# A change to a kernel

A Trainium2 kernel in raw Bass. Each change is traced through the code before it is run; then its result is given, and at the end why.

## The inputs

From the reference program:

~~~python
D_MODEL = 1024
BATCH = 1
SEQ = 1024
DEPTH = 1
DEC_BATCH = 8
DEC_SEQ = 8
PAST_LEN = 1024
PAGE_SIZE = 128
N_HEADS = 8
HEAD_DIM = 64
V_DIM = 2 * HEAD_DIM
QK_WIDTH = N_HEADS * 2 * HEAD_DIM
ATTN_WIDTH = N_HEADS * V_DIM
POOL_WINDOWS = (2, 4, 8, 16)
N_POOL_GROUPS = len(POOL_WINDOWS)
POOL_WIDTH = 1024
POOL_GROUP = POOL_WIDTH // N_POOL_GROUPS
POOL_BUF = max(POOL_WINDOWS) - 1
D_FF = 2816
CONV_W = 3
FFN_BUF = CONV_W - 1
Q_BLOCK = 128
EPS = 1e-6
NEG = -1e30
IN_WIDTH = 2 * QK_WIDTH + ATTN_WIDTH + POOL_WIDTH + 2 * D_MODEL
SPLITS = (QK_WIDTH, 2 * QK_WIDTH, 2 * QK_WIDTH + ATTN_WIDTH,
          2 * QK_WIDTH + ATTN_WIDTH + POOL_WIDTH,
          2 * QK_WIDTH + ATTN_WIDTH + POOL_WIDTH + D_MODEL)
kernel_name = "diffattn_pool_gated_hybrid_step"
~~~

The reference program's inputs, by name, type and shape:

~~~text
x_prompt: float32 [1, 1024, 1024]
x_sample: float32 [8, 8, 1024]
cache_k: float32 [1, 80, 128, 8, 128]
cache_v: float32 [1, 80, 128, 8, 128]
state_pool: float32 [1, 8, 15, 1024]
state_ffn_conv: float32 [1, 8, 2, 5632]
page_table: int32 [8, 8]
norm_mix: float32 [1, 1024]
w_in: float32 [1, 1024, 6144]
q_norm: float32 [1, 2, 64]
k_norm: float32 [1, 2, 64]
lambda_q1: float32 [1, 64]
lambda_k1: float32 [1, 64]
lambda_q2: float32 [1, 64]
lambda_k2: float32 [1, 64]
head_norm: float32 [1, 8, 128]
w_pool: float32 [1, 4, 256, 256]
pool_scale: float32 [1, 4, 256]
w_attn_branch: float32 [1, 1024, 1024]
w_pool_branch: float32 [1, 1024, 1024]
w_out: float32 [1, 1024, 1024]
norm_ffn: float32 [1, 1024]
w_up: float32 [1, 1024, 5632]
conv_w: float32 [1, 3, 5632]
conv_b: float32 [1, 5632]
w_down: float32 [1, 2816, 1024]
~~~

## The kernel

This version passes the check below. Parts that the changes do not touch are left out, as marked.

~~~python
from contextlib import ExitStack
import concourse.bass as bass
from concourse import mybir
F32 = mybir.dt.float32
F32R = mybir.dt.float32r
I32 = mybir.dt.int32
ALU = mybir.AluOpType
ACT = mybir.ActivationFunctionType
AX = mybir.AxisListType
P = 128
EPS = 1e-6
NEG = -1e30
# ... lines 13 to 19 left out
):
    D = x_prompt.shape[2]
    KT = D // P
    SEQ = x_prompt.shape[1]
    NB, NS = x_sample.shape[0], x_sample.shape[1]
    NSAMP = NB * NS
    TOK = SEQ + NSAMP
    QT = SEQ // P
    TT = QT + 1
    NH, VD = cache_k.shape[3], cache_k.shape[4]
    HD = VD // 2
    PAGE = cache_k.shape[2]
    NPG = page_table.shape[1]
# ... lines 33 to 43 left out
    def rows(t):
        return P if t < QT else NSAMP
# ... lines 46 to 74 left out
    ident = const("ident", [P, P])
# ... lines 76 to 78 left out
    qT_s = const("qT_s", [P, NH, NSAMP])
    kT_s = const("kT_s", [P, NH + 1, NSAMP])
# ... lines 81 to 87 left out
    row_max = const("row_max", [P, 2, 2])
# ... lines 89 to 105 left out
    raw = [r(f"raw{i}", [P, TT, 3 * VD]) for i in range(2)]
    qT = [r(f"qT{i}", [P, SEQ]) for i in range(2)]
    kT = [r(f"kT{i}", [P, SEQ]) for i in range(2)]
    e_at = r.at
    E = [r(f"E{i}", [P, 2, SEQ]) for i in range(2)]
    pt_at = r.at
    PTs = [r(f"PTs{i}", [P, 4 * P]) for i in range(2)]
    osb_at = r.at
    osb = r("osb", [P, QT // 2, VD])
    sq = r("sq", [P, 3, 2 * VD])
    PAIRS = KT - 1
    both = r("both", [P, PAIRS, 2 * NSAMP], F32R)
# ... lines 118 to 126 left out
    with ctx:
        PS = ctx.enter_context(nc.psum_tensor("PS", [P, 8, 512], F32))
        scores_ps = PS[:, 0:4, :].rearrange("p (c b) n -> p c (b n)", c=2)
        PJ, B_PT, B_O = 4, 6, 7
        def sem(name):
            return ctx.enter_context(nc.semaphore(name))
# ... lines 133 to 152 left out
        pj_full = sem("pj_full")
        pj_free = sem("pj_free")
        lower_copied = sem("lower_copied")
        sumsq_qk = sem("sumsq_qk")
# ... lines 157 to 164 stand in the diff
        p_ready = sem("p_ready")
        pt_full = sem("pt_full")
        pt_free = sem("pt_free")
        kv_st = [sem(f"kv_st{i}") for i in range(2)]
        o_st = [sem(f"o_st{i}") for i in range(2)]
        class Step:
            def __init__(self, eng, s):
                self.eng, self.s, self.n = eng, s, 0
            def __call__(self, ins):
                self.n = self.n + 1
                ins.then_inc(self.s, 1)
# ... lines 176 to 197 stand in the diff
                bank = 2 * (t % 2) + half
                if t >= 2:
                    e.wait_ge(lo_x, 2 * (t - 2) + half + 1)
                for j in range(4):
                    kt = 4 * half + j
                    ins = e.transpose(PS[:, bank, j * P:j * P + rows(t)],
                                      xt[t % 3][0:rows(t), kt * P:(kt + 1) * P],
                                      ident[0:rows(t), 0:rows(t)])
                ins.then_inc(tr_x, 1)
        def pe_project(e, n, slot, s, between, first=False):
            if s == 0 and not first:
                e.wait_ge(w_tail, n * 3 + 3)
            e.wait_ge(pj_free, n * TT + s + 1)
            bank = PJ + (slot + s) % 2
            for i in range(KT):
                kt = i
                if s == QT:
                    kt = 0 if i == 0 else KT - 1 if i == 1 else i - 1
                if i in between:
                    between[i]()
                if first and kt in (0, 3, 6):
                    e.wait_ge(w_tail, kt // 3 + 1)
                h3 = w_hi[slot][:, kt, :, :].rearrange("p a b -> p (a b)")
                l3 = w_lo[slot][:, kt, :, :].rearrange("p a b -> p (a b)")
                if s == QT and kt < PAIRS:
                    out = PS[:, bank, 0:3 * VD]
                    e.matmul(out, both[:, kt, :], h3, start=kt == 0, stop=False)
                    ins = e.matmul(out, both[:, kt, :], l3, start=False, stop=kt == PAIRS - 1)
                    continue
                a_hi = act_hi[:, kt, s * P:s * P + rows(s)]
                a_lo = act_lo[:, kt, s * P:s * P + rows(s)]
                out = PS[0:rows(s), bank, 0:3 * VD]
                e.matmul(out, a_hi, h3, start=kt == 0, stop=False)
# ... lines 231 to 326 stand in the diff
            for s in range(TT):
                if s + 1 < TT:
                    pe_norm_transposes(e, s + 1)
# ... lines 330 to 336 stand in the diff
            pe_head(e, NH - 2, 0, True)
            pe_head(e, NH - 1, 1, False)
        SPLITS = [(0, 3), (3, 6), (6, KT)]
        def act_split_w(e, m, slot, piece):
            a, b = SPLITS[piece]
            if isinstance(m, int) and m == 0:
                e.wait_ge(w0_ld[piece], 48)
            elif piece == 0:
                e.wait_ge(w_ld, m * 48)
            e.activation(w_hi[slot][:, a:b, :, :], w_raw[:, a:b, :, :], ACT.Copy).then_inc(w_head, 1)
        def act_evac_projection(e, n, slot, s, stored):
            if s == 0:
                e.wait_ge(kv_st[slot], stored * 64 + 1)
                e.wait_ge(pj_free, n * TT + 2)
# ... lines 351 to 425 stand in the diff
                         accum_out=sst[0:rows(t), t % 4, 0:1]).then_inc(sumsq_x, 1)
        def act_phase1(e):
            e.wait_ge(sst_set, 1)
            for t in range(3):
# ... lines 430 to 432 left out
                act_split_w(e, 0, 0, t)
            for t in range(TT):
                for half in range(2):
                    e.wait_ge(tr_x, 2 * t + half + 1)
                    if t == QT:
                        k0, k1 = 4 * half, min(4 * half + 4, PAIRS)
                        e.activation(both[:, k0:k1, 0:NSAMP], PS[:, 2 * (t % 2) + half, 0:(k1 - k0) * P]
                                     .rearrange("p (a b) -> p a b", b=P)[:, :, 0:NSAMP], ACT.Copy)
                    e.activation(act_hi[:, 4 * half:4 * half + 4, t * P:t * P + rows(t)],
                                 PS[:, 2 * (t % 2) + half, :].rearrange("p (a b) -> p a b", b=P)[:, :, 0:rows(t)],
                                 ACT.Copy).then_inc(hi_x, 1)
                if t + 3 < TT:
                    e.wait_ge(sumsq_x, t + 3)
                    act_sumsq_x(e, t + 3)
                if t >= 1:
                    act_evac_projection(e, 0, 0, t - 1, 0)
# ... lines 449 to 457 stand in the diff
                for slot in range(2):
                    act_head(e, i * 2 + slot, slot, True, True, i + slot)
            act_head(e, NH - 2, 0, True, False, NH // 2 - 1)
            act_head(e, NH - 1, 1, False, False, 0)
        def dve_normalize_x(e, t):
            e.wait_ge(rstd_x, t + 1)
            e.scalar_tensor_tensor(out=xt[t % 3][0:rows(t), :], in0=xt[t % 3][0:rows(t), :],
                                   scalar=rst[0:rows(t), t % 4, 0:1], in1=gain_x[0:rows(t), :],
                                   op0=ALU.mult, op1=ALU.mult).then_inc(xn_x, 1)
        def dve_tail_x(e, t):
            for half in range(2):
                e.wait_ge(hi_x, 2 * t + half + 1)
                src = PS[:, 2 * (t % 2) + half, :].rearrange("p (a b) -> p a b", b=P)[:, :, 0:rows(t)]
# ... lines 471 to 474 left out
                e.tensor_tensor(act_lo[:, 4 * half:4 * half + 4, t * P:t * P + rows(t)], src,
                                act_hi[:, 4 * half:4 * half + 4, t * P:t * P + rows(t)].bitcast(F32),
                                ALU.subtract).then_inc(lo_x, 1)
        def dve_add_upper(e, n, slot):
            e.wait_ge(lower_copied, n + 1)
            dst = raw[slot][0:NSAMP, QT, :]
            e.tensor_tensor(dst, dst, PS[NSAMP:2 * NSAMP, PJ + (slot + QT) % 2, 0:3 * VD], ALU.add).then_inc(pj_free, 1)
        def dve_sumsq_qk(e, step, n, slot, g):
            e.wait_ge(pj_free, n * TT + 3 * g + 3 + 2)
            src = raw[slot][:, 3 * g:3 * g + 3, 0:2 * VD]
            step(e.tensor_tensor(sq[:, :, :], src, src, ALU.mult))
            e.tensor_reduce(ss[:, 0:12].rearrange("p (t c) -> p t c", t=3),
                            sq[:, :, :].rearrange("p t (c d) -> p t c d", d=HD), AX.X, ALU.add).then_inc(sumsq_qk, 1)
        def dve_scale_qk(e, n, slot, g):
            e.wait_ge(rstd_qk, n * 3 + g + 1)
            src = raw[slot][:, 3 * g:3 * g + 3, 0:2 * VD].rearrange("p t (c d) -> p t c d", d=HD)
            e.tensor_tensor(src, src, rs[:, 0:12].rearrange("p (t c) -> p t c", t=3).unsqueeze(3)
# ... lines 492 to 501 stand in the diff
            n = (s + 1) * P
            b = s % 2
            step(e.reciprocal(rden[:, b, :], den[:, b, :]))
            e.tensor_scalar(E[b][:, 0, 0:n], E[b][:, 0, 0:n], rden[:, b, 0:1], None, ALU.mult)
            step(e.tensor_scalar(rden[:, b, 1:2], rden[:, b, 1:2], neglam[:, 0:1], None, ALU.mult))
            e.scalar_tensor_tensor(out=E[b][:, 0, 0:n], in0=E[b][:, 1, 0:n], scalar=rden[:, b, 1:2],
                                   in1=E[b][:, 0, 0:n], op0=ALU.mult, op1=ALU.add).then_inc(p_ready, 1)
        def dve_head(e, step, h, slot, proj):
            for s in range(TT):
# ... lines 511 to 518 left out
                if proj and s in (3, 6):
                    dve_sumsq_qk(e, step, h + 1, 1 - slot, s // 3 - 1)
                if proj and s in (4, 7):
                    dve_scale_qk(e, h + 1, 1 - slot, s // 3 - 1)
                if proj and s == QT:
                    dve_add_upper(e, h + 1, 1 - slot)
        DVE_HEAD = 4 * QT + 3
        def dve_phase1(e, step):
            e.memset(sst[:, :, :], 1.0).then_inc(sst_set, 1)
            for slot in range(2):
                step(e.memset(raw[slot][NSAMP:P, QT, :], 0.0))
# ... lines 530 to 544 left out
            e.tensor_reduce(lam_s[:, 0:2], lam_v[:, 0:2, :], AX.X, ALU.add).then_inc(lam_step, 1)
# ... lines 546 to 566 left out
        def pool_rstd(e, step, dst, src, width, n):
            step(e.tensor_tensor(dst, src, inv_n[n][:, 0:width], ALU.mult))
            step(e.tensor_tensor(dst, dst, eps_t[0:dst.shape[0], 0:width], ALU.add))
            return e.tensor_tensor(dst, dst, neghalf[0:dst.shape[0], 0:width], ALU.pow)
# ... lines 571 to 573 left out
        def pool_gain_qk(e, n, slot, g):
            e.wait_ge(scaled_qk, n * 3 + g + 1)
            part = raw[slot][:, 3 * g:3 * g + 3, 0:2 * VD]
            e.tensor_tensor(part, part, gain_qk[:, :].unsqueeze(1).to_broadcast([P, 3, 2 * VD]),
                            ALU.mult).then_inc(gained_qk, 1)
        def pool_split_w(e, m, slot, piece):
            a, b = SPLITS[piece]
            e.wait_ge(w_head, m * 3 + piece + 1)
            e.tensor_tensor(w_lo[slot][:, a:b, :, :], w_raw[:, a:b, :, :],
                            w_hi[slot][:, a:b, :, :].bitcast(F32), ALU.subtract).then_inc(w_tail, 1)
        def pool_head(e, step, h, slot, proj, split):
# ... lines 585 to 604 stand in the diff
            step(e.memset(eps_t[:, :], EPS))
            for n, tile in inv_n.items():
                step(e.memset(tile[:, :], 1.0 / n))
            e.affine_select(out=ident[:, :], in_=ident[:, :], compare_op=ALU.not_equal, fill=1.0, base=0,
                            pattern=[[-1, P]], channel_multiplier=1).then_inc(consts, 1)
            e.sem_inc(pj_free, 2)
            for s in (fm_free, fm_full):
                e.sem_inc(s, 2 + N_U)
            for s in (kv_st[0], kv_st[1], o_st[1], os_st[0], os_st[1], st_st, os_full, os_copied, pt_free,
                      exp_done, pts_copied):
# ... lines 615 to 618 left out
            step(e.memset(kT_s[:, NH, :], 0.0))
# ... lines 620 to 627 left out
        def pool_phase1(e, step):
            for t in range(TT):
                e.wait_ge(sumsq_x, t + 1)
                pool_rstd(e, step, rst[:, t % 4, 0:1], sst[:, t % 4, 0:1], 1, D).then_inc(rstd_x, 1)
                if t < 3:
                    pool_split_w(e, 0, 0, t)
# ... lines 634 to 638 left out
            pool_split_w(e, 1, 1, 0)
# ... lines 640 to 656 left out
        def sp_load_w(e, m):
            for x in range(3):
                e.dma_start(w_raw[:, :, x, :], w_in_v[:, :, bass.ds(m * VD + x * D, VD)]).then_inc(w_ld, 16)
        def sp_store_kv(e, h, slot):
            e.wait_ge(gained_qk, h * 3 + 3)
            for dst_p, dst_s, x in ((k_prompt, k_sample, 1), (v_prompt, v_sample, 2)):
                e.dma_start(dst_p[0, 0][:, bass.ds(h, 1), :].rearrange("(t p) a d -> p t (a d)", p=P),
                            raw[slot][:, 0:QT, x * VD:(x + 1) * VD]).then_inc(kv_st[slot], 16)
                e.dma_start(dst_s[0][:, :, bass.ds(h, 1), :].rearrange("b q a d -> (b q) (a d)"),
                            raw[slot][0:NSAMP, QT, x * VD:(x + 1) * VD]).then_inc(kv_st[slot], 16)
        def sp_load_x(e, t):
# ... lines 668 to 670 left out
            e.dma_start(xt[t % 3][0:rows(t), :], src).then_inc(x_ld[t % 3], 16)
# ... lines 672 to 711 left out
        HG = NH // 2
# ... lines 713 to 751 left out
        N_FP = 6
# ... lines 753 to 755 left out
        V_LAG = 11
        STEPS = NB * NPG + V_LAG
        places = [1, 3, 5] + [b * NPG + j for b in range(1, NB) for j in (0, 2, 4, 6)] + [NB * NPG, NB * NPG + 2]
# ... lines 759 to 763 left out
        def pe_chunk(e, p, between):
            n, c = divmod(p, NC)
            use = NH * TT + p
            if c == 0:
                e.wait_ge(fw_tail, n + 1)
            e.wait_ge(pj_free, use + 1)
            c0, cw = CHUNKS[c]
            for kt in range(KT):
                if kt in between:
                    between[kt]()
                for w, x, first, last in ((fw_hi, act_hi, True, False), (fw_hi, act_lo, False, False), (fw_lo, act_hi, False, True)):
                    ins = e.matmul(PS[:, PJ + use % 2, 0:cw], w[n % 2][:, kt, :], x[:, kt, c0:c0 + cw],
                                   start=first and kt == 0, stop=last and kt == KT - 1)
            ins.then_inc(pj_full, 1)
        def act_chunk(e, p):
            n, c = divmod(p, NC)
            use = NH * TT + p
            c0, cw = CHUNKS[c]
            if p == 0:
                e.wait_ge(pj_free, use + 2)
            if c == 0 and n > N_FP:
                act_spill(e, n - 1)
            if c == 0 and n >= N_FP + 2:
                e.wait_ge(ga_st[(n - N_FP) % 2], 16 * ((n - N_FP) // 2))
            e.wait_ge(pj_full, use + 1)
            dst = sig_p[:, n, c0:c0 + cw] if n < N_FP else ga_ring[(n - N_FP) % 2][:, c0:c0 + cw]
            e.activation(dst, PS[:, PJ + use % 2, 0:cw], ACT.Copy).then_inc(pj_free, 1)
            if c == NC - 1 and n + 2 <= N_U:
                fm_head(e, n + 2, n % 2)
        def act_spill(e, n):
            m = n - N_FP
            e.wait_ge(pj_free, 2 + NH * TT + NC * (n + 1))
            e.dma_start(ga_dram[:, m, :], ga_ring[m % 2][:, :]).then_inc(ga_st[m % 2], 16)
        def pool_chunk(e, p):
            n, c = divmod(p, NC)
            if c == NC - 1 and n + 2 <= N_U:
                fm_tail(e, n + 2, n % 2)
                e.wait_ge(fw_tail, n + 3)
        def sp_chunk(e, p):
            n, c = divmod(p, NC)
# ... lines 804 to 810 stand in the diff
                e.wait_ge(kv_st[i], NH // 2 * 64 + 1)
        def pe_key_page(e, b, j):
            g = b * NPG + j
            e.wait_ge(k_ld[g % RK], 16 * (g // RK + 1))
            for odd in range(2):
                idx = 2 * j + odd
                e.wait_ge(kt_copied, b * KT_PER + idx - 1 if idx else b * KT_PER)
                for q in range(HG):
                    h = 2 * q + odd
                    ins = e.transpose(PS[:, B_KT + odd, q * PAGE:(q + 1) * PAGE], k_pg[g % RK][:, h * VD:(h + 1) * VD], ident[:, :])
# ... lines 821 to 835 left out
        def pe_new_scores(e, b):
            for odd in range(2):
                for q in range(HG):
                    h = 2 * q + odd
                    ins = e.matmul(PS[4 * NS * q:4 * NS * (q + 1), B_NEW, 0:NSAMP], queries(b, h), kT_s[:, h, :],
                                   start=odd == 0, stop=odd == 1)
            ins.then_inc(sc_new, 1)
        def pe_probs(e, b):
            e.wait_ge(pick_done, b + 1)
            for j in range(NPG):
                ins = e.matmul(PS[:, B_PTS, j * NH * NS:(j + 1) * NH * NS], es[b % 2][:, j * PAGE:(j + 1) * PAGE],
                               pick_r[b % 2][:, :], start=True, stop=True)
# ... lines 848 to 854 stand in the diff
            if j == 0:
                e.wait_ge(pts_copied, 2 * b + 3)
            g = b * NPG + j
# ... lines 858 to 871 left out
        def pages_at(step):
            keys = divmod(step, NPG) if step < NB * NPG else None
            scores = divmod(step - 1, NPG) if 1 <= step <= NB * NPG else None
            values = divmod(step - V_LAG, NPG) if step >= V_LAG else None
            return keys, scores, values
        def pe_phase2(e):
            for step in range(STEPS):
                keys, scores, values = pages_at(step)
# ... lines 880 to 883 left out
                if values:
                    pe_value_page(e, *values)
                    if values[1] == NPG - 1:
                        pe_value_page(e, values[0], NPG)
# ... lines 888 to 896 left out
        def act_key_page(e, b, j):
            for odd in range(2):
# ... lines 899 to 902 left out
                e.activation(ktp[idx % 4][:, :], PS[:, B_KT + odd, :], ACT.Copy).then_inc(kt_copied, 1)
# ... lines 904 to 910 left out
        def act_take_values(e, b):
            e.wait_ge(os_st[b % 2], b // 2 * (16 * NH) + 1)
            e.wait_ge(os_full, b + 2)
            e.activation(os_sb[b % 2][:, :], PS[:, B_OS, 0:2 * VD], ACT.Copy).then_inc(os_copied, 1)
        def act_phase2(e):
            e.wait_ge(o_st[0], NH * 16)
            e.wait_ge(o_st[1], NH * 16 + 1)
            for step in range(STEPS):
                keys, scores, values = pages_at(step)
# ... lines 920 to 925 left out
                if values and values[0] >= 1 and values[1] < 4:
                    if values[1] == 0:
                        e.wait_ge(os_copied, values[0] + 1)
# ... lines 929 to 936 left out
        def dve_keys(e, step, b):
# ... lines 938 to 946 left out
            step(e.tensor_reduce(smax[:, par, 1:2], s_new[:, par, :], AX.X, ALU.max))
# ... lines 948 to 970 left out
        def pool_queries(e, step, b):
# ... lines 972 to 974 left out
            for c in range(2):
                dst = q_blk[b % 2][:, :].rearrange("p (g r x) -> p g r x", g=HG, r=2)
                src = qT_s[:, :, :].rearrange("p (g r) t -> p g r t", g=HG)
                ins = e.tensor_copy(dst[c * HD:(c + 1) * HD, :, :, c * NS:(c + 1) * NS],
                                    src[c * HD:(c + 1) * HD, :, :, b * NS:(b + 1) * NS])
                if c == 0:
                    step(ins)
# ... lines 982 to 992 stand in the diff
                pool_chunk(e, p)
            for s in range(STEPS):
                b, j = divmod(s, NPG)
# ... lines 996 to 999 left out
        def sp_load_page(e, g, ring, sems, cache):
            page = e.value_load(pgt[0:1, g:g + 1], min_val=0, max_val=NPHYS - 1)
            e.dma_start(ring[g % len(ring)][:, :], cache[0, bass.ds(page, 1)].rearrange("a p h d -> (a p) (h d)")
# ... lines 1003 to 1013 left out
        def after_first(j):
            return not (isinstance(j, int) and j == 0)
        def sp_phase2(e):
            e.wait_ge(pg_ld, 16)
            e.wait_ge(pj_full, NH * TT)
# ... lines 1019 to 1025 stand in the diff
            for p in range(TT):
                sp_chunk(e, p)
            phase1_over(e)
            for g in range(RV):
# ... lines 1030 to 1131 left out
        def fm_head(e, n, slot, kts=KT):
            e.wait_ge(fw_ld, weights(n) * 16 + 16)
            if isinstance(n, int) and n < N_FILL + 2:
                if n >= 2:
                    e.wait_ge(pj_full, NH * TT + NC * (n - 1))
            elif isinstance(n, int) and n == N_PB:
                fm_done(e, N_PL + KT // 2 - 1)
            else:
                fm_done(e, n - 2)
            e.activation(fw_hi[slot][:, 0:kts, :], fw_raw[:, 0:kts, :], ACT.Copy).then_inc(fw_head, 1)
        def fm_tail(e, n, slot, kts=KT):
            e.wait_ge(fw_head, weights(n) + 1)
            e.tensor_tensor(fw_lo[slot][:, 0:kts, :], fw_raw[:, 0:kts, :],
                            fw_hi[slot][:, 0:kts, :].bitcast(F32), ALU.subtract).then_inc(fw_tail, 1)
        def pe_fm_tile(e, n, slot, hi, lo, ready=None):
# ... lines 1147 to 1195 left out
        def pe_phase3(e):
            e.wait_ge(prep_ld, PREP_LOADS * 16)
            e.wait_ge(os_copied, NB + 1)
            e.wait_ge(pj_free, 2 + NH * TT + NC * N_FILL)
# ... lines 1200 to 1208 left out
            def u_rows_transpose(m):
# ... lines 1210 to 1212 left out
                e.transpose(PS[0:NSAMP + BUF, 7, 0:P], u_col[m % 2][:, :], ident[:, :]).then_inc(ur_full, 1)
            def prefix_transpose(m):
                if m:
                    e.wait_ge(pre_copied, m)
                e.transpose(PS[:, 6, 0:NB * BUF], sp_rows[:, m * P:(m + 1) * P],
                            ident[0:NB * BUF, 0:NB * BUF]).then_inc(pre_full, 1)
# ... lines 1219 to 1248 left out
        def act_phase3(e):
            phase2_over(e)
            e.wait_ge(prep_full, 1)
            for m in range(KT):
# ... lines 1253 to 1263 left out
                e.activation(samples[:, :, 0:BUF], PS[:, 6, 0:NB * BUF].rearrange("p (b x) -> p b x", b=NB),
                             ACT.Copy).then_inc(pre_copied, 1)
# ... lines 1266 to 1268 left out
                e.activation(ext[:, BUF + 2 * CW:BUF + SEQ], PS[:, b + 2, 0:SEQ - 2 * CW], ACT.Copy).then_inc(u_ready, 1)
                e.activation(samples[:, :, BUF:BUF + NS],
                             PS[:, b + 2, SEQ - 2 * CW:TOK - 2 * CW].rearrange("p (b x) -> p b x", b=NB),
                             ACT.Copy).then_inc(fm_free, 1)
# ... lines 1273 to 1287 left out
            def d_parts(kts):
                for kt in kts:
                    e.activation(act_hi[:, kt, :], dT[:, kt, :], ACT.Copy).then_inc(d_head, 1)
# ... lines 1291 to 1301 left out
            def o_part(idx, n_rows, c0):
                e.wait_ge(ot_done, idx * 2 + 2)
                e.activation(act_hi[:, :, bass.ds(c0, n_rows)], o_tmp[:, :, 0:n_rows], ACT.Copy).then_inc(o_head, 1)
# ... lines 1305 to 1309 left out
            def merged_head(n, m, slot, pair):
# ... lines 1311 to 1313 left out
                e.activation(flat(m_hi, m), sa_ring[slot][:, :], ACT.Copy).then_inc(m_head, 1)
# ... lines 1315 to 1327 left out
            e.activation(m_hi[:, KT - 1, :], sa_ring[1][:, :], ACT.Copy).then_inc(m_head, 1)
        def act_u_rows(e, m):
            e.wait_ge(ur_full, m + 1)
            e.activation(u_rows[:, m * P:(m + 1) * P], PS[0:NSAMP + BUF, 7, 0:P], ACT.Copy).then_inc(ur_copied, 1)
        def dve_pool_tile(e, step, m):
# ... lines 1333 to 1336 left out
            while sh < win:
                dst = u_sum[k % 2]
# ... lines 1339 to 1352 left out
        def dve_normalize_o(e, step, idx, n_rows=P):
# ... lines 1354 to 1362 left out
            e.tensor_tensor(v, v, rst[0:n_rows, 0, 0:NH].unsqueeze(2).to_broadcast([n_rows, NH, VD]), ALU.mult).then_inc(scaled_o, 1)
        def dve_take_o(e, idx, n_rows, c0):
# ... lines 1365 to 1370 left out
            e.tensor_tensor(act_lo[:, :, bass.ds(c0, n_rows)], o_tmp[:, :, 0:n_rows],
                            act_hi[:, :, bass.ds(c0, n_rows)].bitcast(F32), ALU.subtract).then_inc(o_tail, 1)
# ... lines 1373 to 1497 left out
        def sp_phase3(e):
# ... lines 1499 to 1515 left out
            with e.Fori(0, KT - 1) as i:
                e.wait_ge(o_tr, i * 2 + 2)
                e.dma_start(o_tile[:, :], o_dram[bass.ds(i * P, P), :]).then_inc(o_ld, 16)
# ... lines 1519 to 1528 left out
            def load_behind_merge(i, slot):
                e.wait_ge(m_sum, i + 1)
                e.dma_start(wo_raw[:, bass.ds(i, 1), :], w_out[0, bass.ds(i * P, P), :].unsqueeze(1)).then_inc(wo_ld, 16)
                e.wait_ge(m_tail, i + 1)
                e.dma_start(sa_ring[slot][:, :].unsqueeze(1), ga_dram[:, bass.ds(i + 2, 1), :]).then_inc(sa_ld[slot], 16)
# ... lines 1534 to 1595 left out
        def act_wo_head(e, kt):
# ... lines 1597 to 1599 left out
            e.activation(wo_hi[:, kt, :], wo_raw[:, kt, :], ACT.Copy).then_inc(wo_head, 1)
# ... lines 1601 to 1604 left out
        def act_phase4(e):
            for kt in range(2, KT):
                act_wo_head(e, kt)
            for t in range(TT + 1):
                if t < TT:
# ... lines 1610 to 1612 left out
                    e.activation(PS[0:rows(t), 4:6, :].rearrange("p a b -> p (a b)"), x1[0:rows(t), t, :], ACT.Square,
                                 accum_out=sst[0:rows(t), t % 4, 0:1]).then_inc(sumsq_h, 1)
                if t:
                    for half in range(2):
                        e.wait_ge(tr_h, 2 * (t - 1) + half + 1)
                        ps, hi, _ = h_half(t - 1, half)
                        e.activation(hi, ps, ACT.Copy).then_inc(hi_h, 1)
        def dve_phase4(e, step):
# ... lines 1621 to 1624 left out
            for t in range(TT):
# ... lines 1626 to 1629 left out
                e.tensor_tensor(v, v, PS[0:rows(t), 2 * (t % 2):2 * (t % 2) + 2, :], ALU.add).then_inc(x1_done, 1)
# ... lines 1631 to 1633 left out
                e.scalar_tensor_tensor(out=xn[0:rows(t), :], in0=x1[0:rows(t), t, :], scalar=rst[0:rows(t), t % 4, 0:1],
                                       in1=gain_h[0:rows(t), :], op0=ALU.mult, op1=ALU.mult).then_inc(xn_h, 1)
# ... lines 1636 to 1645 left out
        def sp_phase4(e):
            e.wait_ge(m_tail, KT)
            for t in range(TT):
                e.wait_ge(wo_tail, min(t, KT - 1) + 1)
                src = x_prompt[0, t * P:(t + 1) * P, :] if t < QT else x_sample.rearrange("b q d -> (b q) d")
                e.dma_start(x1[0:rows(t), t, :], src).then_inc(x1_ld, 16)
# ... lines 1652 to 1667 left out
        DOWN_USES = 2 * TT + 1
# ... lines 1669 to 1706 left out
        def pe_down(e, j, par):
            e.wait_ge(st_copied, 4 * j + 4)
            waited = False
            for u, (what, t, half) in enumerate(down_uses(j)):
                use = j * DOWN_USES + u
                e.wait_ge(dn_free, use + 1)
                bank = 6 + (par + u) % 2
# ... lines 1714 to 1749 left out
        def act_f_head(e, j, par, k):
# ... lines 1751 to 1753 left out
            e.activation(f_hi[i][:, SEQ:TOK].rearrange("p (b x) -> p b x", b=NB), samples(f_c[1], slice(0, NS)),
                         ACT.Copy).then_inc(f_head, 1)
        def act_phase5(e):
            e.wait_ge(f_zeros, 1)
            def unit(j, par, end):
                for q in range(4):
# ... lines 1760 to 1770 left out
                    if q >= 2 and not end:
# ... lines 1772 to 1774 left out
                        e.activation(wd_hi[k][:, :], wd_raw[:, :], ACT.Copy).then_inc(wd_head, 1)
# ... lines 1776 to 1781 left out
                    e.activation(samples(ext, slice(2, 2 + NS)),
                                 PS[:, b + 2, SEQ - 2 * CW:TOK - 2 * CW].rearrange("p (b x) -> p b x", b=NB),
                                 ACT.Copy).then_inc(fm_free, 1)
                    a = (q % 2) * FT + 2 * j + q // 2
                    pre = ffn_pre[:, :, :, :].rearrange("p a b c -> p (a b) c")[:, bass.ds(a, 1), :]
                    e.activation(samples(ext, slice(0, 2)), pre.rearrange("p a (b r) -> p (a b) r", b=NB),
                                 ACT.Copy).then_inc(ext_ready, 1)
                    if end and q == 3:
                        act_wd_last(e, j, 0)
            def act_wd_last(e, j, k):
                e.wait_ge(wd_ld, (2 * j + k) * 16 + 16)
                fm_done(e, N_UP + 4 * j + 2 + k)
                e.activation(wd_last[k][0], wd_raw[:, :], ACT.Copy).then_inc(wd_head, 1)
# ... lines 1795 to 1800 left out
            e.activation(y_part[0:NSAMP, :], x1[NSAMP:P, QT, :], ACT.Copy).then_inc(y_upper, 1)
        def dve_conv(e, step, j, par, q, between=lambda: None):
            x = 4 * j + q
            e.wait_ge(ext_ready, x + 1)
            dst = st_col[par][:, 2 * (q % 2) + q // 2, :]
# ... lines 1806 to 1817 left out
        def dve_product(e, j, par, k, between=lambda: None):
# ... lines 1819 to 1828 left out
        def dve_down(e, j, par, first=0, end=None):
            for u, (what, t, half) in list(enumerate(down_uses(j)))[first:end]:
                e.wait_ge(dn_full, j * DOWN_USES + u + 1)
                bank = 6 + (par + u) % 2
# ... lines 1833 to 1880 left out
        def sp_wait_states(e, j):
            e.wait_ge(dn_free, j * DOWN_USES + (7 if isinstance(j, int) and j == UNITS - 1 else 2 + DOWN_USES))
# ... lines 1883 to 1888 left out
        def sp_load_down(e, kt):
            if after_first(kt):
                e.wait_ge(wd_tail, kt)
            e.dma_start(wd_raw[:, :], w_down[0, bass.ds(kt * P, P), :]).then_inc(wd_ld, 16)
        def sp_phase5(e):
# ... lines 1894 to 1910 left out
            for t in range(TT):
# ... lines 1912 to 1915 left out
                dst = y_prompt[0, t * P:(t + 1) * P, :] if t < QT else y_sample.rearrange("b q d -> (b q) d")
                e.dma_start(dst, x1[0:rows(t), t, :]).then_inc(y_st, 16)
# ... lines 1918 to 1987 left out
~~~

## The check

Each version is built for the chip and then run in the instruction-level simulator with its race detector on. The run must end, and the outputs must be finite and agree with the reference within bounds. A version can fail by a data race, a semaphore race, a deadlock, NaN or inf, wrong values, a read of memory that it has not written, or a refusal by the build. The simulator fills memory that was never written with NaN and refuses most reads of bytes that still belong to an earlier tile.

## Change 1, to the kernel above

~~~diff
--- before.py
+++ after.py
@@ -157,8 +157,10 @@
         rstd_qk = sem("rstd_qk")
         scaled_qk = sem("scaled_qk")
         gained_qk = sem("gained_qk")
-        b7_full = sem("b7_full")
-        b7_free = sem("b7_free")
+        qk_full = sem("qk_full")
+        qk_free = sem("qk_free")
+        o_full = sem("o_full")
+        o_free = sem("o_free")
         s_full = sem("s_full")
         negm_ready = sem("negm_ready")
         exp_done = sem("exp_done")
@@ -176,22 +178,15 @@
                 self.eng.wait_ge(self.s, self.n)
             def loop(self, i, per):
                 self.n = self.n + i * per
-        def bank_uses(proj):
-            order, n = {}, 0
-            for s in range(TT):
-                if s == 2 or (proj and s in (5, 8)):
-                    order["q", s], order["k", s] = n, n + 1
-                    n += 2
-                if s >= 1:
-                    order["o", s] = n
-                    n += 1
-            return order, n
-        USES, USES_PER = bank_uses(True)
-        LAST_USES, LAST_USES_PER = bank_uses(False)
-        FIRST_USES = 4
+        QK_FIRST, QK_PER = 4, 6
         PT_AT = [0, 1, 2, 3, 4, 6, 8, 10, 12]
-        def b_use(h, proj, key):
-            return FIRST_USES + h * USES_PER + (USES if proj else LAST_USES)[key]
+        O_AT = 3 * P
+        def qk_part(h, slot, proj, place):
+            for n, sl, g, places in ((h, slot, 2, (3, 4)), (h + 1, 1 - slot, 0, (5, 6)), (h + 1, 1 - slot, 1, (8, 9))):
+                if place in places and (g == 2 or proj):
+                    part = places.index(place)
+                    return n, sl, g, part, QK_FIRST + h * QK_PER + 2 * ((g + 1) % 3) + part
+            return None
         def pe_norm_transposes(e, t):
             e.wait_ge(xn_x, t + 1)
             for half in range(2):
@@ -231,96 +226,87 @@
                 e.matmul(out, a_hi, l3, start=False, stop=False)
                 ins = e.matmul(out, a_lo, h3, start=False, stop=s < QT and kt == KT - 1)
             ins.then_inc(pj_full, 1)
-        def pe_qk_transposes(e, n, slot, g, use, parts=(0, 1)):
-            for part in parts:
-                if part == 0:
-                    e.wait_ge(gained_qk, n * 3 + g + 1)
-                e.wait_ge(b7_free, use + part)
-                for j in range(3):
-                    t = 3 * g + j
-                    ins = e.transpose(PS[:, B_O, j * P:j * P + rows(t)],
-                                      raw[slot][0:rows(t), t, part * VD:(part + 1) * VD],
-                                      ident[0:rows(t), 0:rows(t)])
-                ins.then_inc(b7_full, 1)
-        def qk_group(h, slot, proj, s):
-            if s == 2:
-                return h, slot, 2, b_use(h, proj, ("q", 2))
-            if proj and s in (5, 8):
-                return h + 1, 1 - slot, s // 3 - 1, b_use(h, proj, ("q", s))
-            return None
+        def pe_qk_transposes(e, n, slot, g, part, use):
+            if part == 0:
+                e.wait_ge(gained_qk, n * 3 + g + 1)
+            e.wait_ge(qk_free, use)
+            for j in range(3):
+                t = 3 * g + j
+                ins = e.transpose(PS[:, B_O, j * P:j * P + rows(t)],
+                                  raw[slot][0:rows(t), t, part * VD:(part + 1) * VD],
+                                  ident[0:rows(t), 0:rows(t)])
+            ins.then_inc(qk_full, 1)
+        def scores_at(s):
+            return 512 if s == 1 else 0
         def pe_scores(e, h, slot, s):
-            if s == 0:
-                e.wait_ge(b7_free, FIRST_USES - 1 + h * USES_PER)
-            e.wait_ge(exp_done, h * QT + s + 1)
+            if s % 3 == 0:
+                e.wait_ge(qk_free, QK_FIRST - 2 + h * QK_PER + 2 * (s // 3))
+            if s != 1:
+                e.wait_ge(exp_done, h * QT + s + 1)
             n = (s + 1) * P
             for c in range(2):
                 for b in range(0, n, 512):
                     w = min(512, n - b)
-                    ins = e.matmul(PS[:, 2 * c + b // 512, 0:w],
+                    ins = e.matmul(PS[:, 2 * c + (scores_at(s) + b) // 512, 0:w],
                                    qT[slot][c * HD:(c + 1) * HD, s * P:(s + 1) * P],
                                    kT[slot][c * HD:(c + 1) * HD, b:b + w], start=True, stop=True)
             ins.then_inc(s_full, 1)
-        def pe_probs_transpose(e, h, s, g):
+        def probs_tail_bank(slot, s):
+            return 1 if s >= QT - 2 else PJ + (1 - slot + s) % 2
+        def pe_probs_transpose(e, h, slot, s, g):
             if g == 0:
                 e.wait_ge(p_ready, h * QT + s + 1)
-            use = h * PT_AT[QT] + PT_AT[s] + g
-            e.wait_ge(pt_free, use + 1)
+                e.wait_ge(pt_free, h * PT_AT[QT] + PT_AT[s] + 1)
+                bank = B_PT
+            elif s < QT - 2:
+                e.wait_ge(pj_free, (h + 1) * TT + s + 2 + 1)
+                bank = probs_tail_bank(slot, s)
+            else:
+                e.wait_ge(exp_done, h * QT + QT + 1)
+                bank = probs_tail_bank(slot, s)
             for j in range(min(4, s + 1 - 4 * g)):
                 kt = 4 * g + j
-                ins = e.transpose(PS[:, B_PT, j * P:(j + 1) * P],
+                ins = e.transpose(PS[:, bank, j * P:(j + 1) * P],
                                   E[s % 2][:, 0, kt * P:(kt + 1) * P], ident[:, :])
             ins.then_inc(pt_full, 1)
-        def pe_values(e, h, slot, s, use_o):
-            e.wait_ge(b7_free, use_o)
+        def pe_values(e, h, slot, s):
+            e.wait_ge(o_free, h * QT + s)
             for kt in range(s + 1):
                 g = kt // 4
                 use = h * PT_AT[QT] + PT_AT[s] + g
                 if kt % 4 == 0:
                     e.wait_ge(pt_free, use + 2)
-                ins = e.matmul(PS[:, B_O, 0:VD], PTs[(PT_AT[s] + g) % 2][:, (kt % 4) * P:(kt % 4 + 1) * P],
+                ins = e.matmul(PS[:, B_O, O_AT:O_AT + VD], PTs[(PT_AT[s] + g) % 2][:, (kt % 4) * P:(kt % 4 + 1) * P],
                                raw[slot][:, kt, 2 * VD:3 * VD], start=kt == 0, stop=kt == s)
-            ins.then_inc(b7_full, 1)
+            ins.then_inc(o_full, 1)
         def pe_head(e, h, slot, proj):
-            for s in range(TT):
-                if s < QT:
-                    pe_scores(e, h, slot, s)
-                def first_group():
-                    if s >= 1:
-                        pe_probs_transpose(e, h, s - 1, 0)
-                def second_group():
-                    if s >= 5:
-                        pe_probs_transpose(e, h, s - 1, 1)
-                group = qk_group(h, slot, proj, s)
-                def q_part():
-                    if group:
-                        pe_qk_transposes(e, *group, parts=(0,))
-                def k_part():
-                    if group:
-                        pe_qk_transposes(e, *group, parts=(1,))
-                def matmuls(between):
-                    if proj:
-                        pe_project(e, h + 1, 1 - slot, s, between)
-                    else:
-                        pe_chunk(e, s, between)
-                def first_and_q():
-                    first_group()
-                    q_part()
-                def q_and_first():
-                    q_part()
-                    first_group()
-                def k_and_second():
-                    k_part()
-                    second_group()
-                if s == QT:
-                    matmuls({3: q_and_first, 5: k_and_second})
-                elif s < 5:
-                    matmuls({2: first_and_q, 5: k_part})
+            def project(s, between={}):
+                if proj:
+                    pe_project(e, h + 1, 1 - slot, s, between)
                 else:
-                    first_group()
-                    q_part()
-                    matmuls({2: second_group, 5: k_part})
-                if s >= 1:
-                    pe_values(e, h, slot, s - 1, b_use(h, proj, ("o", s)))
+                    pe_chunk(e, s, between)
+            def probs(s, place):
+                pe_probs_transpose(e, h, slot, s, 0)
+                if s >= 4:
+                    pe_probs_transpose(e, h, slot, s, 1)
+                part = qk_part(h, slot, proj, place)
+                if part:
+                    pe_qk_transposes(e, *part)
+            def last_two():
+                pe_values(e, h, slot, QT - 2)
+                probs(QT - 1, QT + 1)
+            for s in range(2):
+                pe_scores(e, h, slot, s)
+            for s in range(2):
+                project(s)
+            for s in range(2, QT):
+                probs(s - 2, s)
+                pe_scores(e, h, slot, s)
+                pe_values(e, h, slot, s - 2)
+                project(s)
+            probs(QT - 2, QT)
+            project(QT, {4: last_two})
+            pe_values(e, h, slot, QT - 1)
         def pe_phase1(e):
             e.wait_ge(consts, 1)
             pe_norm_transposes(e, 0)
@@ -330,7 +316,8 @@
                 e.wait_ge(lo_x, 2 * s + 2)
                 pe_project(e, 0, 0, s, {}, first=s == 0)
                 if s in (5, 8):
-                    pe_qk_transposes(e, 0, 0, s // 3 - 1, 2 * (s // 3 - 1))
+                    for part in range(2):
+                        pe_qk_transposes(e, 0, 0, s // 3 - 1, part, 2 * (s // 3 - 1) + part)
             with e.Fori(0, NH // 2 - 1) as i:
                 for slot in range(2):
                     pe_head(e, i * 2 + slot, slot, True)
@@ -351,75 +338,70 @@
             e.wait_ge(pj_full, n * TT + s + 1)
             e.activation(raw[slot][0:rows(s), s, :], PS[0:rows(s), PJ + (slot + s) % 2, 0:3 * VD],
                          ACT.Copy).then_inc(lower_copied if s == QT else pj_free, 1)
-        def act_evac_qk(e, n, slot, g, use, parts=(0, 1)):
-            for part in parts:
-                dst, dst_s = ((qT, qT_s), (kT, kT_s))[part]
-                e.wait_ge(b7_full, use + part + 1)
-                w = 3 * P if g < 2 else 2 * P
-                if g < 2:
-                    e.activation(dst[slot][:, 3 * g * P:3 * g * P + w], PS[:, B_O, 0:w],
-                                 ACT.Copy).then_inc(b7_free, 1)
-                else:
-                    e.activation(dst_s[:, bass.ds(n, 1), :], PS[:, B_O, w:w + NSAMP].unsqueeze(1), ACT.Copy)
-                    e.activation(dst[slot][:, 3 * g * P:3 * g * P + w], PS[:, B_O, 0:w],
-                                 ACT.Copy).then_inc(b7_free, 1)
-        def act_evac_probs(e, h, s, g):
+        def act_evac_qk(e, n, slot, g, part, use):
+            dst, dst_s = ((qT, qT_s), (kT, kT_s))[part]
+            e.wait_ge(qk_full, use + 1)
+            w = 3 * P if g < 2 else 2 * P
+            if g == 2:
+                e.activation(dst_s[:, bass.ds(n, 1), :], PS[:, B_O, w:w + NSAMP].unsqueeze(1), ACT.Copy)
+            e.activation(dst[slot][:, 3 * g * P:3 * g * P + w], PS[:, B_O, 0:w],
+                         ACT.Copy).then_inc(qk_free, 1)
+        def act_evac_probs(e, h, slot, s, g):
             use = h * PT_AT[QT] + PT_AT[s] + g
             e.wait_ge(pt_full, use + 1)
             w = min(4, s + 1 - 4 * g) * P
-            e.activation(PTs[(PT_AT[s] + g) % 2][:, 0:w], PS[:, B_PT, 0:w], ACT.Copy).then_inc(pt_free, 1)
+            bank = probs_tail_bank(slot, s) if g else B_PT
+            e.activation(PTs[(PT_AT[s] + g) % 2][:, 0:w], PS[:, bank, 0:w], ACT.Copy).then_inc(pt_free, 1)
         def act_exp(e, h, s):
             e.wait_ge(negm_ready, h * QT + s + 1)
             n = (s + 1) * P
             for c in range(2):
-                ins = e.activation(E[s % 2][:, c, 0:n], scores_ps[:, c, 0:n], ACT.Exp,
+                ins = e.activation(E[s % 2][:, c, 0:n], scores_ps[:, c, scores_at(s):scores_at(s) + n], ACT.Exp,
                                    bias=negm[:, s % 2, c:c + 1], scale=SCALE,
                                    accum_out=den[:, s % 2, c:c + 1])
             ins.then_inc(exp_done, 1)
         def act_head(e, h, slot, proj, split, stored):
-            for s in range(TT):
-                if split and s in (0, 3, 6):
-                    if s == 0:
-                        e.wait_ge(pj_full, h * TT + TT)
-                    act_split_w(e, h + 2, slot, s // 3)
-                elif proj and not split and s in (0, 3):
-                    if s == 0:
-                        e.wait_ge(pj_full, h * TT + TT)
-                    fm_head(e, s // 3, s // 3)
-                group = qk_group(h, slot, proj, s)
-                def take_matmuls():
-                    if proj:
-                        act_evac_projection(e, h + 1, 1 - slot, s, stored)
-                    else:
-                        act_chunk(e, s)
-                if group and s == QT:
-                    act_evac_qk(e, *group, parts=(0,))
-                if s >= 1:
-                    act_evac_probs(e, h, s - 1, 0)
-                if group and s < QT:
-                    act_evac_qk(e, *group, parts=(0,))
-                if group and s == QT:
-                    act_evac_qk(e, *group, parts=(1,))
-                if s >= 5:
-                    act_evac_probs(e, h, s - 1, 1)
-                if s < QT:
-                    act_exp(e, h, s)
-                if group and s < QT:
-                    act_evac_qk(e, *group, parts=(1,))
-                take_matmuls()
-                if s >= 1:
-                    use = b_use(h, proj, ("o", s))
-                    if s == 1:
-                        e.wait_ge(o_st[1], h * 16 + 1)
-                    if s == QT // 2 + 1:
-                        e.wait_ge(o_st[0], h * 16 + 16)
-                    e.wait_ge(b7_full, use + 1)
-                    e.activation(osb[:, (s - 1) % (QT // 2), :], PS[:, B_O, 0:VD], ACT.Copy).then_inc(b7_free, 1)
-                if s in (QT // 2, QT):
-                    half = s // (QT // 2) - 1
-                    e.wait_ge(b7_free, use + 1)
+            def probs(s, place):
+                act_evac_probs(e, h, slot, s, 0)
+                if s >= 4:
+                    act_evac_probs(e, h, slot, s, 1)
+                part = qk_part(h, slot, proj, place)
+                if part:
+                    act_evac_qk(e, *part)
+            def values(s):
+                if s == 0:
+                    e.wait_ge(o_st[1], h * 16 + 1)
+                if s == QT // 2:
+                    e.wait_ge(o_st[0], h * 16 + 16)
+                e.wait_ge(o_full, h * QT + s + 1)
+                e.activation(osb[:, s % (QT // 2), :], PS[:, B_O, O_AT:O_AT + VD], ACT.Copy).then_inc(o_free, 1)
+                if s % (QT // 2) == QT // 2 - 1:
+                    half = s // (QT // 2)
+                    e.wait_ge(o_free, h * QT + s + 1)
                     e.dma_start(o_dram[half * SEQ // 2:(half + 1) * SEQ // 2, bass.ds(h * VD, VD)]
                                 .rearrange("(t p) d -> p t d", p=P), osb[:, :, :]).then_inc(o_st[half], 16)
+            def take_matmuls(s):
+                if proj:
+                    act_evac_projection(e, h + 1, 1 - slot, s, stored)
+                else:
+                    act_chunk(e, s)
+            for s in range(QT):
+                if s >= 2:
+                    probs(s - 2, s)
+                    values(s - 2)
+                act_exp(e, h, s)
+                if s == 0 and proj:
+                    e.wait_ge(pj_full, h * TT + TT)
+                if split and s in (0, 1, 3):
+                    act_split_w(e, h + 2, slot, (0, 1, 3).index(s))
+                elif proj and not split and s in (0, 3):
+                    fm_head(e, s // 3, s // 3)
+                take_matmuls(s)
+            probs(QT - 2, QT)
+            values(QT - 2)
+            probs(QT - 1, QT + 1)
+            take_matmuls(QT)
+            values(QT - 1)
         def act_sumsq_x(e, t):
             e.wait_ge(x_ld[t % 3], 16 * (t // 3 + 1))
             e.activation(junk[0:rows(t), :], xt[t % 3][0:rows(t), :], ACT.Square,
@@ -449,9 +431,11 @@
                 if t >= 6:
                     act_split_w(e, 1, 1, t - 6)
                 if t == 6:
-                    act_evac_qk(e, 0, 0, 0, 0)
+                    for part in range(2):
+                        act_evac_qk(e, 0, 0, 0, part, part)
             act_evac_projection(e, 0, 0, TT - 1, 0)
-            act_evac_qk(e, 0, 0, 1, 2)
+            for part in range(2):
+                act_evac_qk(e, 0, 0, 1, part, 2 + part)
             e.wait_ge(lam_step, 1)
             e.activation(lam_s[:, 2:4], lam_s[:, 0:2], ACT.Exp).then_inc(lam_step, 1)
             with e.Fori(0, NH // 2 - 1) as i:
@@ -492,10 +476,10 @@
                             .to_broadcast([P, 3, 4, HD]), ALU.mult).then_inc(scaled_qk, 1)
         def dve_max(e, step, h, s):
             e.wait_ge(s_full, h * QT + s + 1)
-            n = (s + 1) * P
-            diag = scores_ps[:, :, s * P:n]
+            at0, n = scores_at(s), (s + 1) * P
+            diag = scores_ps[:, :, at0 + s * P:at0 + n]
             step(e.tensor_tensor(diag, diag, causal[:, :].unsqueeze(1).to_broadcast([P, 2, P]), ALU.add))
-            step(e.tensor_reduce(row_max[:, s % 2, :], scores_ps[:, :, 0:n], AX.X, ALU.max))
+            step(e.tensor_reduce(row_max[:, s % 2, :], scores_ps[:, :, at0:at0 + n], AX.X, ALU.max))
             e.tensor_scalar(negm[:, s % 2, :], row_max[:, s % 2, :], -SCALE, None, ALU.mult).then_inc(negm_ready, 1)
         def dve_probs(e, step, h, s):
             e.wait_ge(exp_done, h * QT + s + 2)
@@ -585,20 +569,16 @@
             for s in range(TT):
                 if s == 0:
                     pool_rstd_qk(e, step, h, 2)
-                    if split:
-                        pool_split_w(e, h + 2, slot, 0)
-                    elif proj:
-                        fm_tail(e, 0, 0)
+                if split and s in (0, 1, 3):
+                    pool_split_w(e, h + 2, slot, (0, 1, 3).index(s))
+                elif proj and not split and s in (0, 3):
+                    fm_tail(e, s // 3, s // 3)
                 if s == 1:
                     pool_gain_qk(e, h, slot, 2)
                 if proj and s in (4, 7):
                     pool_gain_qk(e, h + 1, 1 - slot, s // 3 - 1)
                 if proj and s in (3, 6):
                     pool_rstd_qk(e, step, h + 1, s // 3 - 1)
-                    if split:
-                        pool_split_w(e, h + 2, slot, s // 3)
-                    elif s == 3:
-                        fm_tail(e, 1, 1)
         def pool_constants(e, step):
             step(e.memset(ident[:, :], 0.0))
             step(e.memset(neghalf[:, :], -0.5))
@@ -804,7 +784,7 @@
             if c == 0 and n >= 1 and n + 2 <= N_U:
                 fm_load(e, n + 2, gate_cols(n + 2) if n + 2 < N_U else w_in_cols(COL_U))
         def phase1_over(e):
-            e.wait_ge(b7_free, b_use(NH - 1, False, ("o", TT - 1)) + 1)
+            e.wait_ge(o_free, NH * QT)
             e.wait_ge(o_st[0], NH * 16)
             e.wait_ge(o_st[1], NH * 16 + 1)
             for i in range(2):
@@ -848,7 +828,7 @@
             ins.then_inc(pts_full, 1)
             e.wait_ge(os_copied, b + 1)
             if b == 0:
-                e.wait_ge(b7_free, b_use(NH - 1, False, ("o", TT - 1)) + 1)
+                e.wait_ge(o_free, NH * QT)
             e.matmul(PS[:, B_OS, 2 * VD:2 * VD + NH * NS], es[b % 2][:, PASTK:PASTK + PAGE], pick_r[b % 2][:, :],
                      start=True, stop=True).then_inc(pts_full, 1)
         def pe_value_page(e, b, j):
@@ -982,11 +962,11 @@
             ins.then_inc(qb_ready, 1)
             e.wait_ge(qb_ready, b + 1)
         def pool_phase2(e, step):
-            e.wait_ge(b7_free, b_use(NH - 2, True, ("o", TT - 1)) + 1)
+            e.wait_ge(o_free, (NH - 1) * QT)
             e.wait_ge(kv_st[0], NH // 2 * 64 + 1)
             for par in range(2):
                 step(e.memset(q_blk[par][:, :], 0.0))
-            e.wait_ge(b7_free, b_use(NH - 1, False, ("k", 2)) + 1)
+            e.wait_ge(qk_free, QK_FIRST + (NH - 1) * QK_PER + 2)
             for b in range(2):
                 pool_queries(e, step, b)
             for p in range(TT):
@@ -1019,7 +999,7 @@
             for g in range(2):
                 sp_load_keys(e, g)
             sp_store_kv(e, NH - 1, 1)
-            e.wait_ge(b7_free, b_use(NH - 2, True, ("o", TT - 1)) + 1)
+            e.wait_ge(o_free, (NH - 1) * QT)
             e.wait_ge(kv_st[0], NH // 2 * 64 + 1)
             for g in range(2, RK):
                 sp_load_keys(e, g)
~~~

### Trace

1. The diff, in order.
- Semaphores: `b7_full`/`b7_free` become `qk_full`/`qk_free` and `o_full`/`o_free`.
- Numbering: `bank_uses` goes; `QK_FIRST`, `QK_PER`, `O_AT = 3 * P` and `qk_part` come. Bank 7 is now split into columns 0:384 (q/k transposes) and 384:512 (values).
- PE: `pe_qk_transposes` does one part; scores of s=1 move to banks 1 and 3; second probability groups move to a PJ bank or bank 1; `pe_head` runs values two steps behind.
- ACT: evacuations and `act_head` are reordered to match, and the weight splits move to s = 0, 1, 3.
- Phase 1: part loops on PE and ACT.
- DVE: `dve_max` takes the column offset.
- Pool: `pool_head` splits at 0, 1, 3.
- Phase 2 entries: waits on `o_free` and `qk_free`.

2. q/k counts. Phase 1 makes uses 0 to 3. For head h, group 2 has uses 4+6h and 5+6h, group 0 of h+1 has 6+6h and 7+6h, group 1 has 8+6h and 9+6h. The places 3,4,5,6,8,9 produce that order. `e.wait_ge(qk_free, use)` needs all earlier uses freed. Scores at s=0 need 2+6h (group 0 of h, last use 6h+1), at s=3 need 4+6h, at s=6 need 6+6h (last use 5+6h). Phase 2 waits for 4+42+2 = 48, the two group 2 uses of head 7. The counts close.

3. Value counts. `pe_values` waits `o_free >= h*QT+s`; ACT waits `o_full >= h*QT+s+1` and then frees. At h=0, s=0 the threshold is 0; the last head ends at 64, which is `NH * QT`. These close.

4. Scores of s=1. `scores_at(1)` is 512, so the matmuls go to banks 1 and 3 while s=0 uses 0 and 2. Scores 0 already waited for `exp_done` of the previous head's s=7. The tail of probabilities 7 in bank 1 was evacuated before `pe_values(7)` passed `pt_free`. The DVE diagonal is 512+128 to 768, inside banks 1 and 3. Scores 2 wait `h*QT+3`, which, with the initial count read off `dve_probs` (`s + 2`), is exp 1 finished. Closed by that wait.

5. Second groups. For s=4 in head 0 (slot 0), bank is PJ+(1+4)%2 = PJ+1, the bank of projection 4 and of projection 6. The wait is `pj_free >= 9+4+3 = 16`; with two initial increments that is 14 uses freed, projection 4 (use 13) among them. Projection 6 then writes the bank, but `pe_values(4)` stands before it and waits for the second group's `pt_free`. In the last head the chunk bank is (72+s)%2 = s%2, and (1-1+s)%2 is equal. For s=6 and 7, bank 1 waits for exp 7; tail 7 follows `pe_values(6)`, which waited for tail 6. Closed.

6. PTs and E reuse. ACT writes a PTs slot after `pt_full` of transposes that PE issued behind the values of the preceding s. The Trainium skill's TensorE page says matmuls start and complete in program order, so the old reads are over. `act_exp` of s follows the evacuation of probabilities s-2 on ACT, whose `pt_full` shows that E was read. Closed by `e.wait_ge(pt_full, use + 1)`.

7. Can the new order hang? In trip 3 PE needs P(1), which needs exp 1 (ACT trip 1); ACT trip 3 needs those transposes, then exp 3 needs scores 3, which needs only exp 2. In the end part PE's `last_two` sits inside projection 8; ACT takes probabilities 6, values 6, probabilities 7 and only then projection 8. Pool's splits at 0, 1, 3 match ACT's. No cycle shows. The inner order of `dve_head` is left out, so its detail is not judged.

8. Accumulation in bank 7. A q/k transpose clears the bank's written bits, as does a `start` matmul. Does one fall inside a values group? `pe_values` issues kt=0..s without a callback, and transposes never accumulate. Closed by the plain loop. Data also stays apart: 0:384 against 384:512.

9. Engines in bank 7 at the same time. Before, one `b7_free` chain made each PE use wait for ACT's read of the previous use, q, k or o alike. Now take place 3 of head 0. PE: `probs(1, 3)` transposes P(1), then group 2 part 0 into bank 7 columns 0:320 and increments `qk_full` (use 4); then scores 3, with waits `qk_free >= 4` and `exp_done >= 4`; then `pe_values(1)`, with waits `o_free >= 1` and `pt_free >= 1+2 = 3`. ACT: `act_evac_probs(1)` brings `pt_free` to 3, and then `act_evac_qk` reads bank 7 with `PS[:, B_O, w:w + NSAMP]` and `PS[:, B_O, 0:w]`, bringing `qk_free` to 5.

10. Does anything make PE wait for that read? `qk_free >= 4` is met by phase 1 alone. `o_free >= 1` is the take of values 0, one trip back. `pt_free >= 3` is raised by the ACT instruction just before the read. `exp_done >= 4` is exp 2, earlier still. So PE may write `PS[:, B_O, O_AT:O_AT + VD]` while ACT reads columns 0:256 of the same bank on the same partitions. If `pt_free` is PE's last missing wait, both start together.

11. The other places. Place 4 has scores 4 between, with `exp_done` of exp 3, older than the read. Place 5 is the same. Place 6: scores 6 wait 6+6h, met by group 2. At place 8 only four projection steps stand between, with no wait on `qk_free`. At place 9 nothing waits for it before `pe_values(7)`. Every q/k part has the pair, in every projecting head.

12. The reverse direction. The transposes at place 3 wait only for `gained_qk` and `qk_free`, while ACT's read of values 0 releases `o_free`, which PE first waits on later, in `pe_values(1)`. That pair is unordered too, though a projection separates them in time.

13. Is that a fault, with the columns disjoint? The Trainium skill's PSUM page says a TensorE write and a ScalarE access to one bank × quadrant at once raise a collision even at disjoint columns, and that guarding must be by bank. The code elsewhere respects it: `e.wait_ge(os_copied, b + 1)` stands before a write into `B_OS` at 2*VD onwards, although the copy reads only 0:2*VD. So the column split does not replace the removed order.

14. Phase 2 entries. `e.wait_ge(o_free, NH * QT)` comes after all q/k frees in ACT's order, so nothing is lost there.

15. Weighing. Counts, byte ranges, accumulation and progress close. What remains is bank 7 in the first head: ACT's q/k evacuation against PE's values matmuls, with no wait between. The forecast is a PSUM bank conflict reported as a race. The doubt is whether the detector judges by bank or by bytes; by bytes alone the version would pass.

Verdict before the run: it fails with a data race (chance of passing: 27 in 100).

### Result

The version failed with a data race.

~~~text
PsumBankConflict: PSUM bank conflict (core 0): PE WRITE(PS) and the earlier Activation READ(PS) both use PSUM bank 7, partitions 0-31, and nothing orders them: the earlier instruction is Activation instruction #59 and engine PE is only synchronized with Activation instructions through #58.
Prior Instruction I-3553 : ACT Activation wait:S[o_full]>=R[Activation_tmp_3501] out=[dt.float32@osb_91_set:[[512, 128], [1, 128]]] in=[dt.float32@PS_set+3968:[[4096, 128], [1, 128]], 0, 1, 0] func=ActivationFunctionType.Copy  update:S[o_free]++1
Current Instruction I-8307 :  PE Matmult wait:S[qk_free]>=R[PE_tmp_8304] out=[dt.float32@PS_set+3584:[[4096, 128], [1, 128]]] in=[dt.float32@ident_49_set:[[128, 128], [1, 128]], dt.float32@raw0_81_set+2304:[[3456, 128], [1, 128]]] start_tensor_calc=True stop_tensor_calc=True is_transpose=True tile_size=(128, 128) tile_position=(0, 0) 
~~~

## Trying a fix

Step 12 found this pair: the read at PS+3968 (3584 + `O_AT`) is the values take, Activation #59. The group 2 transpose from raw0+2304 writes PS+3584, ordered only through #58. Bank 7 needs mutual waits on `o_free` and `qk_free`, which also mends steps 9 to 11.

~~~diff
--- before.py
+++ after.py
@@ -270,5 +270,7 @@
                                   E[s % 2][:, 0, kt * P:(kt + 1) * P], ident[:, :])
             ins.then_inc(pt_full, 1)
-        def pe_values(e, h, slot, s):
+        def pe_values(e, h, slot, proj, s):
+            parts = min(s, 4) + max(s - 5, 0) if proj else min(s, 2)
+            e.wait_ge(qk_free, QK_FIRST + h * QK_PER + parts)
             e.wait_ge(o_free, h * QT + s)
             for kt in range(s + 1):
@@ -292,7 +294,8 @@
                 part = qk_part(h, slot, proj, place)
                 if part:
+                    e.wait_ge(o_free, h * QT + place - 2)
                     pe_qk_transposes(e, *part)
             def last_two():
-                pe_values(e, h, slot, QT - 2)
+                pe_values(e, h, slot, proj, QT - 2)
                 probs(QT - 1, QT + 1)
             for s in range(2):
@@ -303,9 +306,9 @@
                 probs(s - 2, s)
                 pe_scores(e, h, slot, s)
-                pe_values(e, h, slot, s - 2)
+                pe_values(e, h, slot, proj, s - 2)
                 project(s)
             probs(QT - 2, QT)
             project(QT, {4: last_two})
-            pe_values(e, h, slot, QT - 1)
+            pe_values(e, h, slot, proj, QT - 1)
         def pe_phase1(e):
             e.wait_ge(consts, 1)
~~~

Before a q/k part at `place`, values 0 to `place - 3` are freed, `place - 2` takes. Before values 0 to 7, the freed parts of the head number 0, 1, 2, 3, 4, 4, 5, 6, or at most 2 without projection. ACT takes bank 7 in PE's order, so neither wait closes a cycle. The main risk is a second fault, hidden so far, in a reordered buffer or a left-out line. Chance of passing: 77 in 100.

The patched version passed the check.

The run confirms the waits in both directions: the bank conflict is gone and no deadlock or semaphore race appears. It did not test either direction alone, and the patched version was not run on a chip. By the code the patch cures the fault. It gives up the overlap of ACT's reads with PE's writes in bank 7, which the bank rule forbids, and the PE instructions behind each wait stand behind it too; the column split and the delayed values stay. No other printed place shows the same slip.

## Why change 1 failed

The deciding rule is bank × partition quadrant, not columns: the Trainium skill's PSUM page has a TensorE write and a ScalarE access collide there even at disjoint columns. Before the change, the single `b7_free` chain ordered q, k and value uses alike. By the same page a chip would be harmed whenever the accesses overlap: error 1004 and wrong reads. How often they would is not measured.

The trace in hindsight. Steps 9 and 13 decided it: the split removed the bank order, and columns do not restore it. Step 12 found the very pair in the message.

Step 15 is false in "What remains is bank 7 in the first head: ACT's q/k evacuation against PE's values matmuls". Step 12's pair also remains, and it is the one reported.

Step 8, "transposes never accumulate", is too wide. The skill page says so for 1- or 2-byte elements. These are float32 and overwrite because `start_tensor_calc=True`.

Step 11's "in every projecting head" is too narrow: `g == 2 or proj` gives the last head its group 2 parts at places 3 and 4 too.

Step 7 is too narrow in "scores 3, which needs only exp 2": at s=3 `pe_scores` also waits for `qk_free` at 4+6h, as steps 2 and 9 say. This wait makes no cycle.

The doubt about bank or bytes is settled: bank. Step 4 inferred the initial `exp_done`, and step 7 left the order inside `dve_head` unjudged. The pair of steps 9 to 11 is real by the code, though the message does not report it; the patched version orders it through the `qk_free` wait in `pe_values`.

To carry over. When one semaphore chain over a PSUM bank is split into two by column range, check, for each of the two ranges, that every PE write and every ACT read of the other range in the same bank and quadrant are still ordered, by a direct wait or by a chain of waits.
